# A change to a kernel

A Trainium2 kernel in Tile. Each change is traced through the code before it is run; then its result is given, and at the end why.

## The inputs

From the reference program:

~~~python
D_MODEL = 1024
BATCH = 1
SEQ = 1024
DEPTH = 1
N_RET_HEADS = 4
RET_QK_DIM = 128
RET_V_DIM = 2 * RET_QK_DIM
RET_QK_W = N_RET_HEADS * RET_QK_DIM
RET_V_W = N_RET_HEADS * RET_V_DIM
CHUNK = 128
ROPE_BASE = 10000.0
POOL_WINDOWS = (2, 4, 8, 16)
POOL_GROUPS = len(POOL_WINDOWS)
POOL_GROUP_DIM = 128
POOL_W = POOL_GROUPS * POOL_GROUP_DIM
D_FF = 4 * D_MODEL
IN_COLS = 2 * RET_QK_W + 2 * RET_V_W + POOL_W + 2 * D_MODEL
EPS = 1e-6
kernel_name = "hybrid_retention_pool_gated_block"
_drawn_inputs = setup_inputs
def setup_inputs(seed: int = 0) -> dict:
    key = jax.random.key(seed)
    ks = jax.random.split(key, 16)
    L = DEPTH
    f32 = jnp.float32
    def nrm(k, shape, fan_in):
        return jax.random.normal(k, shape, f32) * (fan_in ** -0.5)
    def gain(k, shape):
        return 1.0 + 0.02 * jax.random.normal(k, shape, f32)
    return {
        "x": jax.random.normal(ks[0], (BATCH, SEQ, D_MODEL), f32),
        "ln_mix": gain(ks[1], (L, D_MODEL)),
        "w_in": nrm(ks[2], (L, D_MODEL, IN_COLS), D_MODEL),
        "b_gate": 0.02 * jax.random.normal(ks[3], (L, 2 * D_MODEL), f32),
        "gn_gain": gain(ks[4], (L, RET_V_W)),
        "w_ret_up": nrm(ks[5], (L, RET_V_W, D_MODEL), RET_V_W),
        "pool_w": nrm(ks[6], (L, POOL_GROUPS, POOL_GROUP_DIM, POOL_GROUP_DIM), POOL_GROUP_DIM),
        "pool_scale": gain(ks[7], (L, POOL_W)),
        "w_pool_up": nrm(ks[8], (L, POOL_W, D_MODEL), POOL_W),
        "w_o": nrm(ks[9], (L, D_MODEL, D_MODEL), D_MODEL),
        "ln_mlp": gain(ks[10], (L, D_MODEL)),
        "w_up": nrm(ks[11], (L, D_MODEL, D_FF), D_MODEL),
        "w_down": nrm(ks[12], (L, D_FF, D_MODEL), D_FF),
        "ln_final": gain(ks[13], (D_MODEL,)),
    }
def setup_inputs(seed=0):
    import zlib
    import numpy as np
    out = dict(_drawn_inputs(seed))
    spreads = {}
    factors = {'ln_mix': 3.295,
     'b_gate': 8.0,
     'gn_gain': 30.74,
     'pool_scale': 23.947,
     'ln_mlp': 12.996,
     'ln_final': 7.477}
    for name, (base, spread) in spreads.items():
        noise = np.random.default_rng([zlib.crc32(name.encode()), seed]).standard_normal(out[name].shape)
        drawn = base * np.exp(spread * noise) if base else spread * noise
        out[name] = __import__('jax').numpy.asarray(drawn.astype(out[name].dtype))
    for name, factor in factors.items():
        out[name] = (out[name] * factor).astype(out[name].dtype)
    return out
~~~

## The kernel

This version passes the check below.

~~~python
from contextlib import ExitStack
import numpy as np
import concourse.bass as bass
import concourse.tile as tile
from concourse import mybir
from concourse._compat import with_exitstack
from concourse.masks import make_identity
F32 = mybir.dt.float32
F32R = mybir.dt.float32r
AF = mybir.ActivationFunctionType
ALU = mybir.AluOpType
PSUM = bass.MemoryType.PSUM
P = 128
D = 1024
S = 1024
KT = D // P
TT = S // P
HALF = 512
NH = 4
DK = 128
DV = 256
CH = 128
WINDOWS = (2, 4, 8, 16)
DFF = 4096
NF = DFF // P
NJ = NF // 2
NLAST = 4
BUILD = ((0,), (1,), (2, 3), ())
BESIDE = {
    1: ("pool", 0), 3: ("pool", 1), 4: ("ret", 0), 5: ("pool", 2),
    6: ("ret", 1), 7: ("pool", 3), 8: ("ret", 2), 9: ("ret", 3),
}
EPS = 1e-6
GAMMA = [1.0 - 2.0 ** (-5.0 - h) for h in range(NH)]
V_LNM, V_GNG, V_BG, V_PSC, V_LNL, V_LNF, V_N = 0, 8, 16, 32, 36, 44, 52
@with_exitstack
def block_kernel(ctx: ExitStack, tc: tile.TileContext, a: dict, out: bass.AP):
    nc = tc.nc
    ctx.enter_context(nc.allow_low_precision("float32 operands are carried as exact pairs"))
    consts = ctx.enter_context(tc.tile_pool(name="consts", bufs=1))
    apool = ctx.enter_context(tc.tile_pool(name="apool", bufs=1))
    wpool = ctx.enter_context(tc.tile_pool(name="wpool", bufs=4))
    rpool = ctx.enter_context(tc.tile_pool(name="rpool", bufs=2))
    stat = ctx.enter_context(tc.tile_pool(name="stat", bufs=2))
    pmm = ctx.enter_context(tc.tile_pool(name="pmm", bufs=5, space=PSUM))
    paux = ctx.enter_context(tc.tile_pool(name="paux", bufs=3, space=PSUM))
    nc.scalar.preload_act_table_set("sigmoid_and_others")
    idle = apool.tile([P, HALF], mybir.dt.bfloat16, tag="a", name="idle", bufs=5)
    nc.vector.memset(idle, 0.0)
    awake = pmm.tile([P, HALF], F32, tag="mm", name="awake")
    for i in range(12):
        nc.tensor.matmul(awake, idle[:, :P], idle, start=True, stop=True)
    ident = consts.tile([P, P], F32, name="ident")
    make_identity(nc, ident)
    ones = consts.tile([P, 2], F32, name="ones")
    nc.gpsimd.memset(ones, 1.0)
    nhalf = consts.tile([P, 4], F32, name="nhalf")
    nc.gpsimd.memset(nhalf, -0.5)
    vec = consts.tile([P, V_N], F32, name="vec")
    decays = consts.tile([P, 3, NH], F32, name="decays")
    mask = consts.tile([P, NH, CH], F32, tag="mask", name="mask")
    corr = consts.tile([P, 4, 16], F32, name="corr")
    BUFS = {"h": 16, "r": 16, "a": 5, "e": 4}
    def a_tile(tag, name, dtype=F32, shape=(P, S)):
        return apool.tile(list(shape), dtype, tag=tag, name=name, bufs=BUFS[tag])
    def pair_tile(tag, name):
        return a_tile(tag, name, F32R, (P, 2, HALF))
    def mm_bank(name):
        return pmm.tile([P, HALF], F32, tag="mm", name=name)
    def aux_bank(name):
        return paux.tile([P, HALF], F32, tag="aux", name=name)
    def w_tile(name, dtype=F32R):
        return wpool.tile([P, 2 * S], dtype, tag="w", name=name)
    def load_raw(src, name):
        raw = rpool.tile([P, S], F32, tag="raw", name=f"raw_{name}")
        nc.sync.dma_start(raw, src)
        return raw
    def split_weights(raw, hi, lo, on_vector=False):
        if on_vector:
            nc.vector.tensor_copy(hi, raw)
        else:
            nc.scalar.activation(hi, raw, AF.Copy)
        nc.vector.tensor_tensor(lo, raw, hi.bitcast(F32), ALU.subtract)
    def load_split(src, hi, lo, name):
        split_weights(load_raw(src, name), hi, lo)
    def load_piece(src, name, cols=P, raw=None, on_vector=False):
        w = w_tile(name)
        raw = raw if raw is not None else load_raw(src, name)
        split_weights(raw, w[:, :S], w[:, S:], on_vector)
        return w.rearrange("p (s k j) -> p s k j", s=2, j=cols)
    def load_wide(src, name, raws=None):
        whi, wlo = w_tile(name + "_hi"), w_tile(name + "_lo")
        for i in range(2):
            sl = slice(i * S, (i + 1) * S)
            raw = raws[i] if raws else load_raw(src[i], f"{name}_{i}")
            split_weights(raw, whi[:, sl], wlo[:, sl])
        return [w.rearrange("p (k j) -> p k j", j=256) for w in (whi, wlo)]
    PASSES = ((0, 0), (0, 1), (1, 0))
    def product(ps, nk, stationary, moving):
        n = nk * len(PASSES)
        i = 0
        for k in range(nk):
            for sa, sb in PASSES:
                nc.tensor.matmul(
                    ps, stationary(k, sa), moving(k, sb), start=i == 0, stop=i == n - 1
                )
                i += 1
    def feature_major(ps, w, x, half, nk=KT, j0=0):
        product(
            ps, nk,
            lambda k, s: w[:, s, k, j0 : j0 + P],
            lambda k, s: x[k][half][:, s, :],
        )
    def split_pair(dst, src):
        nc.scalar.activation(dst[:, 0, :], src, AF.Copy)
        nc.vector.tensor_tensor(dst[:, 1, :], src, dst[:, 0, :].bitcast(F32), ALU.subtract)
    def split_scaled(dst, ps, scale):
        nc.scalar.activation(dst[:, 0, :], ps, AF.Copy, scale=scale)
        nc.vector.scalar_tensor_tensor(
            dst[:, 1, :], ps, scale, dst[:, 0, :].bitcast(F32), ALU.mult, ALU.subtract
        )
    def rstd_of(ssq, name, n):
        tag = f"rstd_{name}" if name[0] == "a" else "rstd"
        rstd = stat.tile([P, n], F32, tag=tag, name=f"rstd_{name}")
        if name[0] == "z":
            nc.scalar.activation(rstd, ssq, AF.Copy, scale=1.0 / D, bias=EPS)
        else:
            nc.vector.tensor_scalar(rstd, ssq, 1.0 / D, EPS, ALU.mult, ALU.add)
        nc.gpsimd.tensor_tensor(rstd, rstd, nhalf[:, :n], ALU.pow)
        return rstd
    def spread(rstd, n, name):
        ps = aux_bank(f"spread_{name}")
        for t in range(n):
            nc.tensor.transpose(
                ps[:, t * P : (t + 1) * P], rstd[:, t : t + 1].to_broadcast([P, P]), ident
            )
        return ps[:, : n * P]
    def token_rstd(sums, name):
        n = sums[0].shape[1] // P
        ps = aux_bank(f"sums_{name}")
        for t in range(n):
            for i, part in enumerate(sums):
                nc.tensor.matmul(
                    ps[:, t : t + 1], part[:, t * P : (t + 1) * P], ones[:, :1],
                    start=i == 0, stop=i == len(sums) - 1,
                )
        return spread(rstd_of(ps[:, :n], name, n), n, name)
    dram = ctx.enter_context(tc.tile_pool(name="dram", bufs=1, space=bass.MemoryType.DRAM))
    def dram_tile(name, shape):
        return dram.tile(list(shape), F32, name=name)
    def pair_dram(name, n):
        return dram_tile(name, (n, P, 2, HALF))
    def store_pair(dst, t):
        nc.gpsimd.dma_start(dst, t.bitcast(F32))
    def load_pair(t, src):
        nc.sync.dma_start(t.bitcast(F32), src)
    B11, B21, B22, T1, T2, T3, T4 = range(7)
    def seven(name, src, moving, done, late=False, after=None, tags="a"):
        raw = w_tile(f"raw_{name}", F32)
        nc.sync.dma_start(raw, src)
        raw = raw.rearrange("p (b j) -> p b j", b=4)
        a11, a12, a22, a21 = (raw[:, i, :] for i in range(4))
        tmp = w_tile(f"tmp_{name}", F32).rearrange("p (b j) -> p b j", b=4)
        p1, u2, u4, s3 = (tmp[:, i, :] for i in range(4))
        s1, s2, s4 = a21, a11, a12
        ws = {}
        def stationary(x, src, *adds):
            for dst, u, v in adds:
                nc.vector.tensor_tensor(dst, u, v, ALU.add)
            ws[x] = pair_tile(tags[len(ws) % len(tags)], f"w{x}_{name}")
            split_pair(ws[x], src)
        def mult(ps, x, ks=range(4), start=True):
            for k in ks:
                for n, (sa, sb) in enumerate(PASSES):
                    nc.tensor.matmul(
                        ps, ws[x][:, sa, k * P : (k + 1) * P], moving[x][k][:, sb, :],
                        start=start and k == 0 and n == 0, stop=k == 3 and n == 2,
                        skip_group_check=not start,
                    )
        X, Y = mm_bank(f"ps_X{name}"), aux_bank(f"ps_Y{name}")
        Z, V = mm_bank(f"ps_Z{name}"), mm_bank(f"ps_V{name}")
        groups = {
            B11: (X, (a11,)),
            T2: (Y, (s2, (s3, a11, a21), (s1, a21, a22), (s2, s1, a11))),
            T1: (Z, (s1,)),
            T3: (V, (s3,)),
        }
        rest = range(4)
        if late:
            rest = (3,)
            for x, (ps, made) in groups.items():
                stationary(x, *made)
                mult(ps, x, range(3))
        def opening(x):
            ps, made = groups[x]
            if not late:
                stationary(x, *made)
            mult(ps, x, rest)
        def closing(ps, x, *made):
            stationary(x, *made)
            mult(ps, x, start=False)
        opening(B11)
        nc.scalar.activation(p1, X, AF.Copy)
        opening(T2)
        nc.vector.tensor_tensor(u2, p1, Y, ALU.subtract)
        closing(X, B21, a12)
        done(0, 0, X)
        if after:
            after()
        opening(T1)
        nc.vector.tensor_tensor(u4, u2, Z, ALU.add)
        opening(T3)
        done(1, 1, V, u4)
        closing(Z, B22, s4, (s4, a12, s2))
        done(0, 1, Z, u2)
        closing(V, T4, a22)
        done(1, 0, V, u2)
    def moving_blocks(lo, hi):
        l0, l1 = lo[:, :HALF], lo[:, HALF:]
        h0, h1 = hi[:, :HALF], hi[:, HALF:]
        yield B11, l0
        nc.vector.tensor_tensor(l0, l0, l1, ALU.subtract)
        yield T1, l0
        nc.vector.tensor_tensor(l1, h1, l1, ALU.subtract)
        yield T3, l1
        yield B22, h1
        nc.vector.tensor_tensor(h1, h1, l0, ALU.add)
        yield T2, h1
        yield B21, h0
        nc.vector.tensor_tensor(h0, h1, h0, ALU.subtract)
        yield T4, h0
    xT = a["xT"].rearrange("(k p) t -> p k t", p=P)
    hT = [[None, None] for _ in range(KT)]
    nc.scalar.dma_start(vec, a["vec"])
    raw_q = rpool.tile([P, S], F32, tag="raw", name="raw_w_qT0")
    xt = [[None] * (KT // 2) for _ in range(2)]
    def load_xT(half, pairs=range(KT // 2)):
        for kp in pairs:
            xt[half][kp] = a_tile("r", f"xT{half}_{kp}", shape=(P, 2, HALF))
            nc.sync.dma_start(
                xt[half][kp], xT[:, 2 * kp : 2 * kp + 2, half * HALF : (half + 1) * HALF]
            )
    xs = []
    def load_x(half):
        for t in range(4 * half, 4 * half + 4):
            xs.append(a_tile("r", f"x_{t}"))
            nc.sync.dma_start(xs[t], a["x"][t * P : (t + 1) * P, :])
    xt[0][0] = a_tile("r", "xT0_0", shape=(P, 2, HALF))
    nc.sync.dma_start(raw_q[:, :HALF], a["w_fm"][0][:, :HALF])
    nc.scalar.dma_start(xt[0][0][:, 0, :], xT[:, 0, :HALF])
    nc.sync.dma_start(xt[0][0][:, 1, :], xT[:, 1, :HALF])
    load_xT(0, (1,))
    nc.sync.dma_start(raw_q[:, HALF:], a["w_fm"][0][:, HALF:])
    raw_k = load_raw(a["w_fm"][4], "w_kT0")
    load_xT(0, (2, 3))
    load_xT(1)
    R1 = a_tile("a", "R1")
    load_x(0)
    cosT, sinT = a_tile("r", "cosT"), a_tile("r", "sinT")
    nc.sync.dma_start(cosT, a["cosT"])
    nc.sync.dma_start(sinT, a["sinT"])
    raw_q1 = load_raw(a["w_fm"][1], "w_qT1")
    load_x(1)
    raw_v = [load_raw(a["w_v"][0][0], "w_v0_0")]
    raw_v.append(load_raw(a["w_v"][0][1], "w_v0_1"))
    for t, name in ((mask, "mask"), (decays, "decays"), (corr, "corr")):
        nc.sync.dma_start(t, a[name])
    def gained_half(half, ks=range(KT)):
        for k in ks:
            hT[k][half] = pair_tile("h", f"hT{k}_{half}")
            split_scaled(
                hT[k][half], xt[half][k // 2][:, k % 2, :], vec[:, V_LNM + k : V_LNM + k + 1]
            )
    w_q = w_tile("w_qT0").rearrange("p (s n) -> p s n", s=2)
    for sl in (slice(0, HALF), slice(HALF, S)):
        split_weights(raw_q[:, sl], w_q[:, 0, sl], w_q[:, 1, sl], on_vector=True)
        if sl.start == 0:
            gained_half(0, range(4))
    w_first = {"qT0": w_q.rearrange("p s (k j) -> p s k j", j=P)}
    w_first["kT0"] = load_piece(None, "w_kT0", raw=raw_k)
    gained_half(0, range(4, KT))
    gained_half(1)
    w_first["qT1"] = load_piece(None, "w_qT1", raw=raw_q1)
    rstd1 = []
    for half in range(2):
        sl = slice(half * HALF, (half + 1) * HALF)
        ssq = stat.tile([P, 4], F32, tag="ssq", name=f"ssq_a{half}")
        for t in range(4):
            xh = xs[half * 4 + t]
            nc.scalar.activation(xh, xh, AF.Square, accum_out=ssq[:, t : t + 1])
        rstd1.append(rstd_of(ssq, f"a{half}", 4))
        nc.vector.tensor_copy(R1[:, sl], spread(rstd1[half], 4, f"a{half}"))
        nc.vector.tensor_tensor(cosT[:, sl], cosT[:, sl], R1[:, sl], ALU.mult)
        nc.vector.tensor_tensor(sinT[:, sl], sinT[:, sl], R1[:, sl], ALU.mult)
    def rotary(*wanted):
        ws, dsts = {}, {}
        for col, name in wanted:
            w = w_first.pop(name, None)
            ws[name] = w if w is not None else load_piece(a["w_fm"][col], f"w_{name}")
            dsts[name] = a_tile("r", name)
        order = [(name, half) for half in range(2) for _, name in wanted]
        for name, half in order:
            dst = dsts[name]
            sl = slice(half * HALF, (half + 1) * HALF)
            ps = mm_bank(f"ps_{name}_{half}")
            feature_major(ps, ws[name], hT, half)
            tmp = a_tile("r", f"rot_{name}_{half}", shape=(P, HALF))
            nc.vector.tensor_tensor(dst[:, sl], ps, cosT[:, sl], ALU.mult)
            nc.vector.tensor_tensor(tmp[64:, :], ps[:64, :], sinT[:64, sl], ALU.mult)
            nc.vector.tensor_tensor(tmp[:64, :], ps[64:, :], sinT[64:, sl], ALU.mult)
            nc.vector.tensor_tensor(dst[:, sl], dst[:, sl], tmp, ALU.add)
        return [dsts[name] for _, name in wanted]
    def values(h):
        w = load_wide(a["w_v"][h], f"w_v{h}", raw_v if h == 0 else None)
        v = []
        for pr in range(TT // 2):
            vt = a_tile("r", f"v{h}_{pr}", F32R, (P, 2, 2, DV))
            ps = mm_bank(f"ps_v{h}_{pr}")
            half = pr // 2
            for i in range(2):
                c0 = (pr % 2 * 2 + i) * P
                product(
                    ps[:, i * DV : (i + 1) * DV], KT,
                    lambda k, s: hT[k][half][:, s, c0 : c0 + P],
                    lambda k, s: w[s][:, k, :],
                )
            for i in range(2):
                t = pr % 2 * 2 + i
                split_scaled(
                    vt[:, :, i, :], ps[:, i * DV : (i + 1) * DV], rstd1[half][:, t : t + 1]
                )
            v.append(vt)
        return v
    def exact(ps, lhs, rhs, start=True, stop=True):
        for n, (sa, sb) in enumerate(PASSES):
            nc.tensor.matmul(
                ps, lhs(sa), rhs(sb), start=start and n == 0, stop=stop and n == len(PASSES) - 1
            )
    retn_dram = dram_tile("retn_dram", (KT, P, S))
    def retain(h, qT, kT, v):
        kz, scm = [], []
        for half in range(2):
            ps = aux_bank(f"ps_kt{h}_{half}")
            for t in range(4):
                c = half * 4 + t
                nc.tensor.transpose(
                    ps[:, t * CH : (t + 1) * CH], kT[:, c * CH : (c + 1) * CH], ident
                )
            kz.append(pair_tile("r", f"kz{h}_{half}"))
            split_scaled(kz[half], ps, decays[:, 0, h : h + 1])
            ps = aux_bank(f"ps_s{h}_{half}")
            for t in range(4):
                c = half * 4 + t
                sl = slice(c * CH, (c + 1) * CH)
                nc.tensor.matmul(
                    ps[:, t * CH : (t + 1) * CH], kT[:, sl], qT[:, sl], start=True, stop=True
                )
            pc = ps.rearrange("p (c i) -> p c i", i=CH)
            nc.vector.tensor_tensor(
                pc, pc, mask[:, h : h + 1, :].to_broadcast([P, 4, CH]), ALU.mult
            )
            scm.append(pair_tile("r", f"scm{h}_{half}"))
            split_pair(scm[half], ps)
        def chunk(pairs, c):
            return lambda s: pairs[c // 4][:, s, c % 4 * CH : (c % 4 + 1) * CH]
        def v_of(c):
            return lambda s: v[c // 2][:, s, c % 2, :]
        qp = [pair_tile("r", f"qp{h}_{i}") for i in range(2)]
        for i in range(2):
            split_pair(qp[i], qT[:, i * HALF : (i + 1) * HALF])
        st = a_tile("r", f"st{h}", shape=(P, 4, DV))
        sp = []
        decay = float(GAMMA[h] ** CH)
        for pr in range(4):
            ps = aux_bank(f"ps_kv{h}_{pr}")
            sp.append(a_tile("r", f"sp{h}_{pr}", F32R, (P, 2, 2, DV)))
            for c in range(pr * 2, min(pr * 2 + 2, TT - 1)):
                i = c % 2
                pc = ps[:, i * DV : (i + 1) * DV]
                exact(pc, chunk(kz, c), v_of(c))
                new = st[:, c % 4, :]
                if c == 0:
                    nc.vector.tensor_copy(new, pc)
                else:
                    nc.vector.scalar_tensor_tensor(
                        new, st[:, (c - 1) % 4, :], decay, pc, ALU.mult, ALU.add
                    )
                split_pair(sp[pr][:, :, i, :], new)
        def st_of(c):
            return lambda s: sp[(c - 1) // 2][:, s, (c - 1) % 2, :]
        rn = []
        for half in range(2):
            rt = a_tile("a", f"rn{h}_{half}", shape=(P, 4, DV))
            bst = stat.tile([P, 4, 6], F32, tag="bst", name=f"bst{h}_{half}", bufs=2)
            mv = stat.tile([P, 4, 2], F32, tag="mv", name=f"mv{h}_{half}", bufs=2)
            rs = stat.tile([P, 4], F32, tag="rs", name=f"rs{h}_{half}", bufs=2)
            for pr in range(2):
                ps = aux_bank(f"ps_ret{h}_{half}_{pr}")
                for i in range(2):
                    c = half * 4 + pr * 2 + i
                    pc = ps[:, i * DV : (i + 1) * DV]
                    exact(pc, chunk(scm, c), v_of(c), stop=c == 0)
                    if c > 0:
                        exact(pc, chunk(qp, c), st_of(c), start=False)
                nc.scalar.activation(
                    rt[:, 2 * pr : 2 * pr + 2, :].rearrange("p c e -> p (c e)"), ps, AF.Copy
                )
            for t in range(4):
                nc.vector.bn_stats(bst[:, t, :], rt[:, t, :])
                nc.vector.bn_aggr(mv[:, t, :], bst[:, t, :])
            nc.vector.tensor_scalar(
                rs, mv[:, :, 1], decays[:, 2, h : h + 1], EPS, ALU.mult, ALU.add
            )
            nc.gpsimd.tensor_tensor(rs, rs, nhalf, ALU.pow)
            nc.vector.tensor_scalar(rs, rs, decays[:, 1, h : h + 1], None, ALU.mult)
            nb = stat.tile([P, 4], F32, tag="nb", name=f"nb{h}_{half}", bufs=2)
            nc.vector.scalar_tensor_tensor(nb, mv[:, :, 0], -1.0, rs, ALU.mult, ALU.mult)
            for t in range(4):
                nc.scalar.activation(
                    rt[:, t, :], rt[:, t, :], AF.Identity,
                    bias=nb[:, t : t + 1], scale=rs[:, t : t + 1],
                )
            rn.append(rt)
        return rn
    def transposed(h, rn):
        for e in range(2):
            dst = a_tile("a", f"retn{h}_{e}")
            for half in range(2):
                ps = aux_bank(f"ps_rt{h}_{e}_{half}")
                for t in range(4):
                    nc.tensor.transpose(
                        ps[:, t * P : (t + 1) * P], rn[half][:, t, e * P : (e + 1) * P], ident
                    )
                nc.scalar.activation(dst[:, half * HALF : (half + 1) * HALF], ps, AF.Copy)
            nc.gpsimd.dma_start(retn_dram[2 * h + e], dst)
    ORDER = (B11, T2, T1, T3, B21, B22, T4)
    hx_dram = pair_dram("hx_dram", 28)
    def mixed_blocks(k):
        blocks = []
        for f in (k, k + 4):
            xf = a_tile("e", f"xf{f}")
            nc.gpsimd.dma_start(xf, a["xT"][f * P : (f + 1) * P, :])
            nc.vector.scalar_tensor_tensor(
                xf, xf, vec[:, V_LNM + f : V_LNM + f + 1], R1, ALU.mult, ALU.mult
            )
            blocks.append(xf)
        for x, src in moving_blocks(*blocks):
            t = pair_tile("e", f"hs{x}_{k}")
            split_pair(t, src)
            store_pair(hx_dram[4 * ORDER.index(x) + k], t)
    q, k, v = [None] * NH, [None] * NH, [None] * NH
    q[0], k[0] = rotary((0, "qT0"), (NH, "kT0"))
    (q[1],) = rotary((1, "qT1"))
    v[0] = values(0)
    for h in range(NH):
        n = h + 1
        if n < NH:
            if n > 1:
                (q[n],) = rotary((n, f"qT{n}"))
            (k[n],) = rotary((NH + n, f"kT{n}"))
        rn = retain(h, q[h], k[h], v[h])
        if n < NH:
            transposed(h, rn)
        if n < NH:
            v[n] = values(n)
        for i in BUILD[h]:
            mixed_blocks(i)
    yp_dram = pair_dram("yp_dram", 8)
    u_dram = dram_tile("u_dram", (4, P, S))
    def pool_input(g):
        w = load_piece(a["w_fm"][8 + g], f"w_pu{g}")
        u = a_tile("e", f"u{g}")
        for half in range(2):
            sl = slice(half * HALF, (half + 1) * HALF)
            ps = mm_bank(f"ps_pu{g}_{half}")
            feature_major(ps, w, hT, half)
            nc.vector.tensor_tensor(u[:, sl], ps, R1[:, sl], ALU.mult)
        nc.gpsimd.dma_start(u_dram[g], u)
    def pool(g):
        win = WINDOWS[g]
        cur = u = load_raw(u_dram[g], f"u{g}")
        two = [a_tile("e", f"win{g}_{i}") for i in range(min(2, win // 2))]
        step = 1
        while step < win:
            nx = two[(step.bit_length() - 1) % 2]
            nc.vector.tensor_copy(nx[:, :step], cur[:, :step])
            nc.vector.tensor_tensor(nx[:, step:], cur[:, step:], cur[:, : S - step], ALU.add)
            cur = nx
            step *= 2
        nc.vector.tensor_tensor(cur[:, :16], cur[:, :16], corr[:, g, :], ALU.mult)
        nc.vector.scalar_tensor_tensor(cur, cur, 1.0 / win, u, ALU.mult, ALU.subtract)
        pw = consts.tile([P, 2, P], F32R, tag="mask", name=f"pw{g}")
        pw_raw = rpool.tile([P, P], F32, tag="raw", name=f"pw_raw{g}")
        nc.sync.dma_start(pw_raw, a["pool_w"][:, g * P : (g + 1) * P])
        split_pair(pw, pw_raw)
        for half in range(2):
            pooled = pair_tile("e", f"pooled{g}_{half}")
            split_pair(pooled, cur[:, half * HALF : (half + 1) * HALF])
            ps = aux_bank(f"ps_pw{g}_{half}")
            exact(ps, lambda s: pw[:, s, :], lambda s: pooled[:, s, :])
            dst = pair_tile("e", f"yps{g}_{half}")
            split_scaled(dst, ps, vec[:, V_PSC + g : V_PSC + g + 1])
            store_pair(yp_dram[2 * g + half], dst)
    hx = [[None] * 4 for _ in range(7)]
    for g in range(4):
        pool_input(g)
    for i, x in enumerate(ORDER):
        for k in range(4):
            hx[x][k] = pair_tile("h" if x in (B11, B21, B22) else "r", f"hx{x}_{k}")
            load_pair(hx[x][k], hx_dram[4 * i + k])
    transposed(NH - 1, rn)
    ret_dram = dram_tile("ret_dram", (KT, P, S))
    sg_dram = dram_tile("sg_dram", (2 * KT, P, S))
    gng = stat.tile([P, 2, KT], F32, tag="gng", name="gng", bufs=1)
    for m in range(2):
        nc.vector.tensor_scalar(
            gng[:, m, :], vec[:, V_GNG : V_GNG + KT], -1.0 if m else 1.0, None, ALU.mult
        )
    def mixer_unit(i, late=False, after=None):
        swish = i < 4
        f0 = i if swish else (i - 4) // 4 * KT + i % 4
        tiles = (f0, f0 + 4)
        o = [a_tile("h", f"mx{i}_{f}") for f in tiles]
        if swish:
            for m, f in enumerate(tiles):
                nc.gpsimd.dma_start(o[m], retn_dram[f])
        left = [2, 2]
        def done(m, half, ps, add=None):
            sl = slice(half * HALF, (half + 1) * HALF)
            dst, f = o[m][:, sl], tiles[m]
            sign = -1.0 if m else 1.0
            y = ps
            if swish:
                t = rpool.tile([P, 2, HALF], F32, tag="raw", name=f"sw{f}_{half}")
                z, sig = t[:, 0, :], t[:, 1, :]
            else:
                z = dst
            if add is not None:
                nc.vector.tensor_tensor(z, add, ps, ALU.add)
                y = z
            if swish:
                nc.scalar.activation(sig, y, AF.Sigmoid, scale=sign)
                nc.vector.scalar_tensor_tensor(
                    dst, dst, gng[:, m, f : f + 1], sig, ALU.mult, ALU.mult
                )
                nc.vector.tensor_tensor(dst, dst, y, ALU.mult)
            else:
                nc.scalar.activation(
                    dst, y, AF.Sigmoid, scale=sign, bias=vec[:, V_BG + f : V_BG + f + 1]
                )
            left[m] -= 1
            if not left[m]:
                nc.gpsimd.dma_start(ret_dram[f] if swish else sg_dram[f], o[m])
        seven(f"mx{i}", a["w_mix"][i], hx, done, late=late, after=after)
    rx_dram = pair_dram("rx_dram", 28)
    rx = [[None] * 4 for _ in range(7)]
    def ret_blocks(k):
        blocks = []
        for f in (k, k + 4):
            r = rpool.tile([P, S], F32, tag="raw", name=f"r{f}")
            nc.sync.dma_start(r, ret_dram[f])
            blocks.append(r)
        for x, src in moving_blocks(*blocks):
            t = pair_tile("e", f"rs{x}_{k}")
            split_pair(t, src)
            store_pair(rx_dram[4 * ORDER.index(x) + k], t)
    def load_rx():
        for i, x in enumerate(ORDER):
            for k in range(4):
                rx[x][k] = pair_tile("h" if x in (B11, T1, B22) else "r", f"rx{x}_{k}")
                load_pair(rx[x][k], rx_dram[4 * i + k])
    for i in range(12):
        mixer_unit(i, late=i == 0, after=load_rx if i == 11 else None)
        if i in BESIDE:
            step, n = BESIDE[i]
            (pool if step == "pool" else ret_blocks)(n)
    m_dram = dram_tile("m_dram", (KT, P, S))
    def ret_unit(i, after=None):
        tiles = (i, i + 4)
        o = [a_tile("h", f"m{f}") for f in tiles]
        for m, f in enumerate(tiles):
            nc.gpsimd.dma_start(o[m], sg_dram[f])
        left = [2, 2]
        def done(m, half, ps, add=None):
            dst, y = o[m][:, half * HALF : (half + 1) * HALF], ps
            if add is not None:
                y = rpool.tile([P, HALF], F32, tag="raw", name=f"yr{tiles[m]}_{half}")
                nc.vector.tensor_tensor(y, add, ps, ALU.add)
            nc.vector.scalar_tensor_tensor(
                dst, y, -1.0 if m else 1.0, dst, ALU.mult, ALU.mult
            )
            left[m] -= 1
            if not left[m]:
                nc.gpsimd.dma_start(m_dram[tiles[m]], o[m])
        seven(f"ret{i}", a["w_ret"][i], rx, done, late=i == 0, after=after)
    ypT = []
    def load_pooled():
        for i in range(8):
            y = pair_tile("r", f"ypT{i}")
            load_pair(y, yp_dram[i])
            ypT.append(y)
    for i in range(4):
        ret_unit(i, after=load_pooled if i == 3 else None)
    ypT = [ypT[i : i + 2] for i in range(0, 8, 2)]
    mixT = []
    for f in range(KT):
        if f % 2 == 0:
            w = load_piece(a["w_pool"][f // 2], f"w_po{f}", cols=256)
        sm = w_tile(f"sm{f}", F32).rearrange("p (i t) -> p i t", i=2)
        nc.sync.dma_start(sm[:, 0, :], sg_dram[KT + f])
        nc.sync.dma_start(sm[:, 1, :], m_dram[f])
        pairs = []
        for half in range(2):
            y, m = (sm[:, i, half * HALF : (half + 1) * HALF] for i in range(2))
            ps = mm_bank(f"ps_yp{f}_{half}")
            feature_major(ps, w, ypT, half, nk=4, j0=(f % 2) * P)
            nc.vector.tensor_tensor(y, y, ps, ALU.mult)
            nc.vector.tensor_tensor(m, m, y, ALU.add)
            dst = pair_tile("h", f"mixT{f}_{half}")
            split_pair(dst, m)
            pairs.append(dst)
        mixT.append(pairs)
    x1_dram = dram_tile("x1_dram", (KT, P, S))
    act_dram = [dram_tile(f"act_dram{i}", (NJ, P, 2, HALF)) for i in range(3)]
    act_dram.append(dram_tile("act_dram3", (NJ, P, HALF)))
    sums2 = a_tile("a", "sums2", shape=(P, 2, HALF))
    def add_squares(sums, src, first, name, spare=None):
        if first:
            nc.scalar.activation(sums, src, AF.Square)
        else:
            sq = (spare or mm_bank)(f"sq_{name}")[:, : src.shape[1]]
            nc.scalar.activation(sq, src, AF.Square)
            nc.vector.tensor_tensor(sums, sums, sq, ALU.add)
    h2 = [[None] * 4 for _ in range(7)]
    for k in range(4):
        x1, gained = {}, {}
        order = [(f, half) for f in (k, k + 4) for half in range(2)]
        if k == 3:
            order = [(f, half) for half in range(2) for f in (k, k + 4)]
        ws = {}
        for f, half in order:
            if f not in ws:
                x1[f] = a_tile("a", f"x1_{f}")
                nc.gpsimd.dma_start(x1[f], a["xT"][f * P : (f + 1) * P, :])
                ws[f] = load_piece(a["w_o"][f], f"w_o{f}")
                gained[f] = a_tile("r", f"gained{f}")
            sl = slice(half * HALF, (half + 1) * HALF)
            ps = mm_bank(f"ps_o{f}_{half}")
            feature_major(ps, ws[f], mixT, half)
            nc.vector.tensor_tensor(x1[f][:, sl], x1[f][:, sl], ps, ALU.add)
            add_squares(sums2[:, half, :], x1[f][:, sl], f == 0, f"{f}_{half}")
            nc.scalar.activation(
                gained[f][:, sl], x1[f][:, sl], AF.Copy,
                scale=vec[:, V_LNL + f : V_LNL + f + 1],
            )
        for f in (k, k + 4):
            nc.gpsimd.dma_start(x1_dram[f], x1[f])
        for x, src in moving_blocks(gained[k], gained[k + 4]):
            h2[x][k] = pair_tile("r" if k < 2 else "h", f"mv{x}_{k}")
            split_pair(h2[x][k], src)
    R2 = a_tile("a", "R2")
    for half in range(2):
        sl = slice(half * HALF, (half + 1) * HALF)
        nc.vector.tensor_copy(R2[:, sl], token_rstd([sums2[:, half, :]], f"b{half}"))
    def up(j):
        o = [a_tile(t, f"act{i}_{j}", shape=(P, 2, HALF)) for i, t in enumerate("rrhh")]
        b11, t2, b21, t1, t3, b22, t4 = (o[i // 2][:, i % 2, :] for i in range(7))
        R = [R2[:, :HALF], R2[:, HALF:]]
        def squared_relu(dst, src, half, op):
            nc.vector.scalar_tensor_tensor(dst, src, 0.0, R[half], op, ALU.mult)
            nc.scalar.activation(dst, dst, AF.Square)
        def done(m, half, ps, add=None):
            dst = ((b11, t3), (b21, b22))[m][half]
            if add is not None:
                nc.vector.tensor_tensor(dst, add, ps, ALU.add)
            squared_relu(dst, ps if add is None else dst, half, ALU.min if m else ALU.max)
            if (m, half) == (0, 1):
                nc.vector.tensor_tensor(t1, b11, t3, ALU.subtract)
                nc.vector.tensor_tensor(t3, b22, t3, ALU.subtract)
                nc.vector.tensor_tensor(t2, b22, t1, ALU.add)
                nc.gpsimd.dma_start(act_dram[0][j], o[0])
                nc.gpsimd.dma_start(act_dram[2][j], o[2])
            if (m, half) == (1, 0):
                nc.vector.tensor_tensor(t4, t2, b21, ALU.subtract)
                nc.gpsimd.dma_start(act_dram[1][j], o[1])
                nc.gpsimd.dma_start(act_dram[3][j], t4)
        seven(
            f"up{j}", a["w_up"][j], h2, done, late=j == 0,
            after=begin_down if j == NJ - 1 else None, tags="ae",
        )
    outT = out.rearrange("(f p) t -> f p t", p=P)
    UNITS = range(4)
    T0, TH = slice(0, HALF), slice(HALF, S)
    x1 = [None] * KT
    def load_x1(i):
        t = w_tile(f"x1b_{i}", F32).rearrange("p (h t) -> p h t", h=2)
        nc.vector.tensor_copy(t[:, :, :1], pu[i][:, 1:, :1].to_broadcast([P, 2, 1]))
        for h in range(2):
            x1[i + 4 * h] = t[:, h, :]
            nc.sync.dma_start(t[:, h, :], x1_dram[i + 4 * h])
    def load_row(j, name):
        t = a_tile("r", name)
        nc.sync.dma_start(t, a["w_down"][j * P : (j + 1) * P, :])
        return t[:, :HALF], t[:, HALF:]
    halves = {}
    def load_half(j, c, name):
        if j % 2 == 0:
            halves[c] = a_tile("r", f"{name}_{j}", shape=(P, 2, HALF))
            for i in range(2):
                nc.sync.dma_start(
                    halves[c][:, i, :],
                    a["w_down"][(j + i) * P : (j + i + 1) * P, c * HALF : (c + 1) * HALF],
                )
        return halves[c][:, j % 2, :]
    def load_act(i, j):
        t = a_tile("r", f"ad{i}_{j}", shape=(P, 2, HALF))
        nc.sync.dma_start(t, act_dram[i][j])
        return t[:, 0, :], t[:, 1, :]
    def row_sums(j, name):
        t = rpool.tile([P, 2, HALF], F32, tag="raw", name=f"{name}{j}")
        return t[:, 0, :], t[:, 1, :]
    def pair(src, name):
        t = pair_tile("h", name)
        split_pair(t, src)
        return t
    def add(dst, x, y):
        nc.vector.tensor_tensor(dst, x, y, ALU.add)
    def operands_a(j):
        (a11, a21), a22 = load_row(j, f"wa_lo{j}"), load_half(j + NJ, 1, "wa_hi")
        b11, t2 = load_act(0, j)
        first = pair(a11, f"da11_{j}"), pair(b11, f"db11_{j}")
        s1, s2 = row_sums(j, "sa")
        add(s1, a21, a22)
        add(s2, s1, a11)
        return first, (pair(s2, f"ds2_{j}"), pair(t2, f"dt2_{j}"))
    def operands_b(j):
        (a12, a22), a21 = load_row(j + NJ, f"wb_hi{j}"), load_half(j, 1, "wb_lo")
        b21, t1 = load_act(1, j)
        first = pair(a12, f"da12_{j}"), pair(b21, f"db21_{j}")
        s1, _ = row_sums(j, "sb")
        add(s1, a21, a22)
        return first, (pair(s1, f"ds1_{j}"), pair(t1, f"dt1_{j}"))
    def operands_c(j):
        (a11, a21), (a12, a22) = load_row(j, f"wc_lo{j}"), load_row(j + NJ, f"wc_hi{j}")
        t3, b22 = load_act(2, j)
        s3, s4 = row_sums(j, "sc")
        add(s3, a11, a21)
        first = pair(s3, f"ds3_{j}"), pair(t3, f"dt3_{j}")
        add(s4, a12, a22)
        add(s4, s4, s3)
        return first, (pair(s4, f"ds4_{j}"), pair(b22, f"db22_{j}"))
    t4s = {}
    def operands_d(j):
        a22 = load_half(j + NJ, 1, "wd_hi")
        if j % 2 == 0:
            t4s[0] = a_tile("r", f"ad3_{j}", shape=(P, 2, HALF))
            for i in range(2):
                nc.sync.dma_start(t4s[0][:, i, :], act_dram[3][j + i])
        return ((pair(a22, f"da22_{j}"), pair(t4s[0][:, j % 2, :], f"dt4_{j}")),)
    plan = [(ops, j) for ops in (operands_a, operands_b, operands_c, operands_d) for j in range(NJ)]
    ready = []
    def prepare(n):
        while len(ready) < min(n, len(plan)):
            ops, j = plan[len(ready)]
            ready.append(ops(j))
    def begin_down():
        prepare(2)
    for j in range(NJ):
        up(j)
    def step(banks, wx, j, start=True, units=UNITS, c0=0, n=HALF):
        w, x = wx
        for i in units:
            for m, (sa, sb) in enumerate(PASSES):
                nc.tensor.matmul(
                    banks[i][:, c0 : c0 + n], w[:, sa, i * P : (i + 1) * P],
                    x[:, sb, c0 : c0 + n],
                    start=start and j == 0 and m == 0, stop=j == NJ - 1 and m == 2,
                    skip_group_check=not start,
                )
    def four(name, tag="mm"):
        first = [mm_bank(f"{name}0")]
        return first + [(mm_bank if tag == "mm" else aux_bank)(f"{name}{i}") for i in range(1, 4)]
    sums_all = a_tile("a", "sums3")
    def spare(name):
        return a_tile("h", name, shape=(P, HALF))
    def run(n, j, first, second=None, start=(True, True)):
        prepare(n + 3)
        for banks, wx, st in zip((first, second), ready[n], start):
            step(banks, wx, j, start=st)
        ready[n] = None
    def sweep(s, *args, then=None, **kw):
        for j in range(NJ):
            run(s * NJ + j, j, *args, **kw)
            if then:
                then(j)
    X, Y = four("ps_dnX"), four("ps_dnY", "aux")
    sweep(0, X, Y)
    pu = [a_tile("a", f"pu{i}", shape=(P, 2, HALF)) for i in UNITS]
    p1, u2 = [t[:, 0, :] for t in pu], [t[:, 1, :] for t in pu]
    u4s = [a_tile("e", f"u4_{i}", shape=(P, 2, HALF)) for i in range(2)]
    u4 = [u4s[i // 2][:, i % 2, :] for i in UNITS]
    for i in UNITS:
        nc.scalar.activation(p1[i], X[i], AF.Copy)
    for i in UNITS:
        nc.vector.tensor_tensor(u2[i], p1[i], Y[i], ALU.subtract)
    Z = four("ps_dnZ", "aux")
    def residual(j):
        if j % 2 == 0 and j < 8:
            load_x1(j // 2)
        if j % 2 == 1 and 2 < j < 11:
            i = j // 2 - 1
            add(x1[i][:, TH], x1[i][:, TH], u2[i])
            y = x1[i + 4][:, T0]
            nc.vector.tensor_tensor(y, y, u2[i], ALU.subtract)
    sweep(1, X, Z, start=(False, True), then=residual)
    for i in UNITS:
        add(x1[i][:, T0], x1[i][:, T0], X[i])
    V = four("ps_dnV")
    for i in UNITS:
        add(u4[i], u2[i], Z[i])
    def second_residual(j):
        if j < 4:
            add_squares(sums_all[:, T0], x1[j][:, T0], j == 0, f"z0_{j}", spare)
            y = x1[j + 4][:, TH]
            nc.vector.tensor_tensor(y, y, u4[j], ALU.subtract)
    sweep(2, V, Z, start=(True, False), then=second_residual)
    for i in UNITS:
        y = x1[i + 4][:, TH]
        nc.vector.tensor_tensor(y, y, V[i], ALU.subtract)
    for i in UNITS:
        add(x1[i][:, TH], x1[i][:, TH], Z[i])
    for f in range(KT):
        add_squares(sums_all[:, TH], x1[f][:, TH], f == 0, f"z1_{f}", spare)
    gained = {}
    def gain(f, tokens):
        half, i = tokens is TH, f // 2
        if f % 2 == 0:
            gained[half, i] = a_tile("r", f"o{int(half)}_{i}", shape=(P, 2, HALF))
        nc.scalar.activation(
            gained[half, i][:, f % 2, :], x1[f][:, tokens], AF.Copy,
            scale=vec[:, V_LNF + f : V_LNF + f + 1],
        )
    def finish(i, t0, n, R3):
        o = gained[t0 >= HALF, i][:, :, t0 % HALF : t0 % HALF + n]
        nc.vector.tensor_tensor(
            o, o, R3.rearrange("p (o t) -> p o t", o=1).to_broadcast([P, 2, n]), ALU.mult
        )
        nc.sync.dma_start(
            outT[2 * i : 2 * i + 2, :, t0 : t0 + n].rearrange("f p t -> p f t"), o
        )
    def normalize(j):
        if j < 4:
            gain(2 * j, TH)
            gain(2 * j + 1, TH)
        if j == 3:
            R3 = token_rstd([sums_all[:, TH]], "z1")
            for i in UNITS:
                finish(i, HALF, HALF, R3)
        if 4 <= j < 8:
            gain(j - 4, T0)
    for j in range(NJ - NLAST):
        run(3 * NJ + j, j, V, start=(False,))
        normalize(j)
    prepare(len(plan))
    def last(i, c0, n):
        for j in range(NJ - NLAST, NJ):
            step(V, ready[3 * NJ + j][0], j, start=False, units=(i,), c0=c0, n=n)
        y = x1[i + 4][:, c0 : c0 + n]
        nc.vector.tensor_tensor(y, y, V[i][:, c0 : c0 + n], ALU.subtract)
    for c0 in (0, 256):
        c = slice(c0, c0 + 256)
        for i in UNITS:
            last(i, c0, 256)
            x = x1[i + 4][:, c]
            sq = spare(f"sq_z0_{i + 4}_{c0}")[:, :256]
            nc.scalar.activation(sq, x, AF.Square)
            if i < 3:
                add(sums_all[:, c], sums_all[:, c], sq)
            f = i + 4
            if f % 2 == 0 and c0 == 0:
                gained[False, f // 2] = a_tile("r", f"o0_{f // 2}", shape=(P, 2, HALF))
            nc.scalar.activation(
                gained[False, f // 2][:, f % 2, c], x, AF.Copy,
                scale=vec[:, V_LNF + f : V_LNF + f + 1],
            )
        ps = token_rstd([sums_all[:, c], sq], f"z0_{c0}")
        for i in UNITS:
            finish(i, c0, 256, ps)
def _tables():
    f32 = np.float32
    half = DK // 2
    inv = (f32(10000.0) ** (-np.arange(half, dtype=f32) * f32(2.0) / f32(DK))).astype(f32)
    ang = (np.arange(S, dtype=f32)[:, None] * inv[None, :]).astype(np.float64)
    cos, sin = np.cos(ang).T, np.sin(ang).T
    cosT = np.concatenate([cos, cos], 0).astype(f32)
    sinT = np.concatenate([sin, -sin], 0).astype(f32)
    mask = np.zeros((P, NH, CH), np.float64)
    decays = np.zeros((P, 3, NH), np.float64)
    i = np.arange(CH, dtype=np.float64)
    for h, g in enumerate(GAMMA):
        mask[:, h] = np.where(i[None, :] >= i[:, None], g ** -(i[:, None] + 1.0), 0.0)
        xi = g ** (i + 1.0) * DK ** -0.5
        decays[:, 0, h] = g ** (CH - 1.0 - i)
        decays[:, 1, h] = xi
        decays[:, 2, h] = xi * xi
    corr = np.ones((P, 4, 16), f32)
    for g, w in enumerate(WINDOWS):
        for t in range(w):
            corr[:, g, t] = w / (t + 1.0)
    return {
        "cosT": cosT, "sinT": sinT, "mask": mask.astype(f32),
        "decays": decays.astype(f32), "corr": corr,
    }
def _pieces(w, cols):
    k, n = w.shape[0] // P, w.shape[1] // cols
    return np.ascontiguousarray(
        w.reshape(k, P, n, cols).transpose(2, 1, 0, 3)
    )
def _wide(w):
    n = w.shape[1] // 256
    return np.ascontiguousarray(
        w.reshape(2, 4, P, n, 256).transpose(3, 0, 2, 1, 4).reshape(n, 2, P, S)
    )
def _units(w, first, second):
    k = w.reshape(2, 4, P, -1, P)
    blocks = [k[0][..., first, :], k[1][..., first, :], k[1][..., second, :], k[0][..., second, :]]
    return np.ascontiguousarray(np.stack(blocks).transpose(3, 2, 0, 1, 4)).reshape(-1, P, 2 * S)
def _columns(v):
    return np.asarray(v).reshape(-1, P).T
def kernel(**inputs):
    import concourse.bacc as bacc
    from concourse.bass_utils import run_bass_kernel_spmd as run
    i = {k: np.asarray(v) for k, v in inputs.items()}
    w_in = i["w_in"][0]
    fm = np.concatenate([w_in[:, :1024], w_in[:, 2048:]], axis=1)
    arrays = {
        "x": i["x"][0],
        "vec": np.concatenate(
            [_columns(i[n][0]) for n in ("ln_mix", "gn_gain", "b_gate", "pool_scale", "ln_mlp")]
            + [_columns(i["ln_final"])],
            axis=1,
        ),
        "xT": i["x"][0].T,
        "w_fm": _pieces(
            np.concatenate([fm[:, :1024], fm[:, 2048:2560]], axis=1), P
        ).reshape(-1, P, S),
        "w_mix": np.concatenate(
            [_units(fm[:, n * P : (n + KT) * P], np.arange(4), np.arange(4, 8)) for n in (8, 20, 28)]
        ),
        "w_v": _wide(w_in[:, 1024:2048]),
        "w_ret": _units(i["w_ret_up"][0], np.arange(4), np.arange(4, 8)),
        "pool_w": i["pool_w"][0].transpose(1, 0, 2).reshape(P, -1),
        "w_pool": _pieces(i["w_pool_up"][0], 256).reshape(-1, P, S),
        "w_o": _pieces(i["w_o"][0], P).reshape(-1, P, S),
        "w_up": _units(i["w_up"][0], np.arange(NJ), np.arange(NJ, NF)),
        "w_down": i["w_down"][0],
    }
    arrays.update(_tables())
    arrays = {f"in_{k}_dram": np.ascontiguousarray(v) for k, v in arrays.items()}
    nc = bacc.Bacc("TRN2", target_bir_lowering=False, num_devices=1)
    aps = {
        k[3:-5]: nc.dram_tensor(k, v.shape, mybir.dt.from_np(v.dtype), kind="ExternalInput").ap()
        for k, v in arrays.items()
    }
    out = nc.dram_tensor("out_0_dram", (D, S), F32, kind="ExternalOutput").ap()
    with tile.TileContext(nc, schedule_with_timeline_sim=True) as tc:
        block_kernel(tc, aps, out)
    r = run(nc, [arrays], core_ids=[0])
    return r.results[0]["out_0_dram"].T.reshape(1, S, D)
~~~

## The check

Each version is built for the chip and then run in the instruction-level simulator with its race detector on. The run must end, and the outputs must be finite and agree with the reference within bounds. A version can fail by a data race, a semaphore race, a deadlock, NaN or inf, wrong values, a read of memory that it has not written, or a refusal by the build. The simulator fills memory that was never written with NaN and refuses most reads of bytes that still belong to an earlier tile. Tile gives a tile its slot at its first write; tiles of one tag take their slots in the order in which the code first writes them, while other ready work may be reordered; a deadlock over slots is found when the kernel is built.

## Change 1, to the kernel above

~~~diff
--- before.py
+++ after.py
@@ -439,6 +439,7 @@
         blocks = []
         for f in (k, k + 4):
             xf = a_tile("e", f"xf{f}")
+            nc.vector.tensor_copy(xf[:, :1], R1[:, S - 1 :])
             nc.gpsimd.dma_start(xf, a["xT"][f * P : (f + 1) * P, :])
             nc.vector.scalar_tensor_tensor(
                 xf, xf, vec[:, V_LNM + f : V_LNM + f + 1], R1, ALU.mult, ALU.mult
@@ -506,7 +507,7 @@
         pool_input(g)
     for i, x in enumerate(ORDER):
         for k in range(4):
-            hx[x][k] = pair_tile("h" if x in (B11, B21, B22) else "r", f"hx{x}_{k}")
+            hx[x][k] = pair_tile("rrrrhhh"[i], f"hx{x}_{k}")
             load_pair(hx[x][k], hx_dram[4 * i + k])
     transposed(NH - 1, rn)
     ret_dram = dram_tile("ret_dram", (KT, P, S))
@@ -524,6 +525,9 @@
         if swish:
             for m, f in enumerate(tiles):
                 nc.gpsimd.dma_start(o[m], retn_dram[f])
+        else:
+            for t in o:
+                nc.gpsimd.memset(t[:, :1], 0.0)
         left = [2, 2]
         def done(m, half, ps, add=None):
             sl = slice(half * HALF, (half + 1) * HALF)
@@ -567,7 +571,7 @@
     def load_rx():
         for i, x in enumerate(ORDER):
             for k in range(4):
-                rx[x][k] = pair_tile("h" if x in (B11, T1, B22) else "r", f"rx{x}_{k}")
+                rx[x][k] = pair_tile("errrhhh"[i], f"rx{x}_{k}")
                 load_pair(rx[x][k], rx_dram[4 * i + k])
     for i in range(12):
         mixer_unit(i, late=i == 0, after=load_rx if i == 11 else None)
@@ -594,21 +598,30 @@
                 nc.gpsimd.dma_start(m_dram[tiles[m]], o[m])
         seven(f"ret{i}", a["w_ret"][i], rx, done, late=i == 0, after=after)
     ypT = []
+    w_po, parts = {}, {}
+    def pool_weights(f):
+        w_po[f] = load_piece(a["w_pool"][f // 2], f"w_po{f}", cols=256)
+    def merge_parts(f):
+        parts[f] = w_tile(f"sm{f}", F32).rearrange("p (i t) -> p i t", i=2)
+        nc.sync.dma_start(parts[f][:, 0, :], sg_dram[KT + f])
+        nc.sync.dma_start(parts[f][:, 1, :], m_dram[f])
     def load_pooled():
         for i in range(8):
-            y = pair_tile("r", f"ypT{i}")
+            y = pair_tile("er"[i // 4], f"ypT{i}")
             load_pair(y, yp_dram[i])
             ypT.append(y)
+        pool_weights(0)
+        merge_parts(0)
     for i in range(4):
         ret_unit(i, after=load_pooled if i == 3 else None)
     ypT = [ypT[i : i + 2] for i in range(0, 8, 2)]
     mixT = []
     for f in range(KT):
-        if f % 2 == 0:
-            w = load_piece(a["w_pool"][f // 2], f"w_po{f}", cols=256)
-        sm = w_tile(f"sm{f}", F32).rearrange("p (i t) -> p i t", i=2)
-        nc.sync.dma_start(sm[:, 0, :], sg_dram[KT + f])
-        nc.sync.dma_start(sm[:, 1, :], m_dram[f])
+        if f > 0 and f % 2 == 0:
+            pool_weights(f)
+        if f > 0:
+            merge_parts(f)
+        w, sm = w_po[f - f % 2], parts[f]
         pairs = []
         for half in range(2):
             y, m = (sm[:, i, half * HALF : (half + 1) * HALF] for i in range(2))
~~~

### Trace

1. Hunks in order.
- H1, `mixed_blocks`: adds a VectorE copy of `R1[:, S - 1 :]` into `xf[:, :1]` (tag "e") before the DMA into `xf`.
- H2: `hx` tags become "rrrrhhh" by position in `ORDER`.
- H3, `mixer_unit`: non-swish units get a GpSimd memset of column 0 of both `o` tiles (tag "h").
- H4, `load_rx`: `rx` tags become "errrhhh".
- H5: `ypT` tags become "er"[i // 4]; `pool_weights(0)` and `merge_parts(0)` (tags "w", "raw") move into `load_pooled`, the `after` of `ret_unit(3)`.
- H6: the merge loop takes `w_po[f - f % 2]` and `parts[f]`.

2. H1. `R1[:, 1023:]` is written by `tensor_copy(R1[:, sl], spread(...))` with half 1, earlier in the code. Both operands are SBUF fp32, shape [128, 1]. The DMA then overwrites all of `xf`, a write after a write on one tile, which Tile tracks. The values are unchanged.

3. H2. `ORDER` = (B11, T2, T1, T3, B21, B22, T4). Before: B11, B21, B22 in "h" (12 tiles), 16 in "r". After: B11, T2, T1, T3 in "r" (16), B21, B22, T4 in "h" (12). The counts are equal. The "h" slots hold 16 `hT` tiles, last read by `pool_input(3)`, which precedes the loads. During the mixer units "h" holds 12 `hx` tiles plus 4 slots, two `o` tiles per unit. That fits.

4. H3. Column 0 of `o[m]` is later overwritten by `done(m, 0, ...)`: by the Sigmoid for (0,0), by `tensor_tensor(z, add, ps)` for (1,0). GpSimd on SBUF is legal. The memset moves the first write of both `o` tiles to the start of the unit. With 4 free slots, unit i needs the tiles of unit i-2 released, and their stores to `sg_dram` come earlier in the code. No cycle.

5. H4, tags. B11 goes to "e" (4 of `BUFS["e"]` = 4); T2, T1, T3 to "r" (12); B21, B22, T4 to "h" (12).
- "e": the earlier holders are the `rs` tiles of `ret_blocks(3)` beside unit 9, released after their stores. No "e" tile is made in `mixer_unit` or `ret_unit`, since `seven` there uses `tags="a"`.
- "r": `load_rx` runs in unit 11 after `done(0, 0, X)`. `hx` B11 and T2 are finished, so 8 slots come free. `rx` T1 and T3 partly wait for `hx` T1 and T3, read in `opening(T1)` and `opening(T3)` of unit 11. Those matmuls need nothing from the waiting loads: `raw_mx11` is already loaded and the unit is non-swish.
- "h": `mx11` holds two tiles, already first written by the memset. `hx` B21 is finished, giving 4 slots, and `mx10` gives 2. The other 6 `rx` tiles wait on `hx` B22 and T4 and the `mx11` stores, all of which complete inside unit 11. In the ret units "h" holds 12 `rx` tiles and 4 slots for `m{f}`. The memset is what keeps `o[1]` ahead of the `rx` tiles in the order of first writes.

6. H5, `ypT`. i = 0..3 take "e", held by `rx` B11, whose last read is `opening(B11)` of `ret3`, before `after()`. i = 4..7 take "r", where 12 `rx` tiles leave 4 slots. Both are available. `yp_dram` was written by `pool(0..3)` in the mixer loop.

7. H5, reads moved earlier. `merge_parts(0)` reads `sg_dram[8]` and `m_dram[0]`. `sg_dram[8]`: unit i = 8 has f0 = (4 // 4) * 8 + 0 = 8, stored there. `m_dram[0]`: stored by `ret_unit(0)` with tiles (0, 4). Both are written before `ret_unit(3)` in the code.

8. H5, tag "w", `wpool` with `bufs=4`. How many "w" tiles are live in `ret3` at `after()`?
- `raw_ret3`: written by the DMA, read until `closing(V, T4, a22)`.
- `tmp_ret3`: first written by `activation(p1, X, AF.Copy)`, before `after()`; `u2` is read until `done(1, 0, V, u2)`.
- `w_po0` and `sm0`: the third and fourth tiles.
Their slots are those of `raw_ret2` and `tmp_ret2`, released when `ret2` ends, which does not depend on anything in `ret3`. Four tiles in four slots.

9. Tag "raw", `bufs=2`. `pool_weights(0)` calls `load_raw`, creating `raw_w_po0`. The earlier "raw" tiles are the `yr` tiles of `ret2`; `done(0, 0, X)` has `add` None and makes none. `raw_w_po0` is freed by `split_weights`, which needs the slot of `w_po0`, available by step 8. The `yr` tiles of `ret3` follow: the first takes the other slot, the second the slot freed by the split. Could the sync queue block the load? Even if `raw_w_po0` is issued behind the eight `ypT` loads, these wait only on `opening(B11)` matmuls of `ret3` and free "r" slots. The chain has no return edge.

10. H6, run by hand for "w".
- f = 0: w = `w_po[0]`, sm = `parts[0]`, `j0` = 0.
- f = 1: `sm1` needs a slot held by `raw_ret3` or `tmp_ret3`, freed at the end of `ret3`. It reads `m_dram[1]`. w = `w_po[0]`, `j0` = 128.
- f = 2: `w_po2` takes the other freed slot; `sm2` takes the slot of `sm0`, freed after its `split_pair` calls.
- f = 3: `m_dram[3]` is stored in `ret3`, earlier in the code.
- f = 7: w = `w_po[6]` from `a["w_pool"][3]`, `sg_dram[15]`, `m_dram[7]`.
At most one weight tile and one `sm` tile are needed at a time. The indices match the earlier loop.

11. `mixT` in "h": 16 tiles, needing all `rx` B21, B22, T4 and the `m` tiles released. These end with `ret3`, and `mixT0_0` follows them in the code. Before the change "h" also held 12 `rx` tiles, so the count is still 16 of 16.

12. After the merge loop. `ypT0..3` in "e" are last read at f = 7; the next "e" tiles are the `seven` weights in `up`, much later. In "r", `gained` and `mv` tiles now meet 4 `ypT` tiles instead of 8. All tiles moved between tags are 4 KiB per partition, the size already in those tags, so SBUF use does not grow. PSUM use is untouched.

13. Weighing. No read precedes its writer, no values change, and every tag fits its count. The riskiest new access is the first write of `w_po0` and `sm0` while `raw_ret3` and `tmp_ret3` are live; `wpool` with `bufs=4` closes it, with `tmp_ret3` first written by the `p1` copy ahead of `after()`. The second risk, `rx` waiting for "h" slots in unit 11, is closed by `nc.gpsimd.memset(t[:, :1], 0.0)`. The version should pass; a deadlock found at build is the remaining possibility.

Verdict before the run: it passes the check (chance of passing: 85 in 100).

### Result

The version passed the check. It also gave the right result on a Trainium2 chip.

## Why change 1 passed

A near version deadlocked:

~~~text
DeadlockException: Deadlock detected!
Tile ypT0_5417 (needed by I-5418, InstDMACopy from kernel.py::156) is waiting for a slot of tag 'e' of pool 'apool' (bufs=4); all of that tag's slots are held by rx0_0_4823, rx0_1_4825, rx0_2_4827, rx0_3_4829.
Tile mx11_15_4764 (needed by I-4910, InstTensorTensor from kernel.py::540) is waiting for a slot of tag 'h' of pool 'apool' (bufs=16); all of that tag's slots are held by hx6_0_2940, hx6_1_2942, hx6_2_2944, hx6_3_2946, rx1_0_4855, rx1_1_4857, rx1_2_4859, rx1_3_4861, rx2_0_4863, rx2_1_4865, rx2_2_4867, rx2_3_4869, rx6_0_4871, rx6_1_4873, rx6_2_4875, rx6_3_4877.
[cut]
~~~

From that version to this one:

~~~diff
--- before.py
+++ after.py
@@ -526,4 +526,7 @@
             for m, f in enumerate(tiles):
                 nc.gpsimd.dma_start(o[m], retn_dram[f])
+        else:
+            for t in o:
+                nc.gpsimd.memset(t[:, :1], 0.0)
         left = [2, 2]
         def done(m, half, ps, add=None):
~~~

The tightest place is tag "h" in `mixer_unit(11)`. The rule comes from how Tile allocates: a tile takes its slot at its first write, and tiles of one tag are first written in code order. `load_rx` runs as `after()`, right behind `done(0, 0, X)`, and asks for 12 "h" tiles.

Without the memset, the first write of `o[1]` is `tensor_tensor(z, add, ps)` in `done(1, 1, V, u4)`, behind those loads. The message shows `mx11_15` waiting while `hx6_0..3` and twelve `rx` tiles hold all 16 slots. The `hx6` tiles (T4) are freed only by `closing(V, T4, a22)`. Those matmuls accumulate into bank V, which the stuck add has yet to read, so they cannot run before it and the wait closes on itself; the message is cut before it names the cycle. The `ypT0` wait is a likely consequence, since `ret3` never starts.

`nc.gpsimd.memset(t[:, :1], 0.0)` seats both `o` tiles before `load_rx`, so the last `rx` loads wait instead and are served as unit 11 ends. The message lists rx1, rx2 and rx6 (B21, B22, T4) in "h", matching "errrhhh". The original kernel had no memset, but there `hx` T4 sat in "r", and "h" held `hx` B11, B21 and B22, whose matmuls write only X and Z and so do not wait for the add that reads V.

The trace in hindsight. Step 5 decided it: "The memset is what keeps `o[1]` ahead of the `rx` tiles", and step 13 named the same line as closing the "h" risk. The recount holds: 2 `mx11` tiles, 8 `hx` tiles still live, 6 slots free, 6 `rx` tiles waiting.

No conclusion of a step is false, but two details are loose. Step 4 names stores to `sg_dram`, while units 4 and 5 wait on the tiles of units 2 and 3, which are stored to `ret_dram`. Step 5 has `rx` T1 and T3 partly waiting in "r"; the 8 free slots seat T2 and T1, and only T3 waits, for the slots of `hx` T1.

Step 13 ranked the "w" slots as the riskiest place; the near version's deadlock lies in "h", the risk it placed second. The result settles the remaining doubt about a deadlock at build and confirms that `w_po0` and `sm0` fit beside `raw_ret3` and `tmp_ret3` in four slots. No step rested on left-out lines.

To carry over. When tiles are retagged and prefetched in the middle of a unit, check that every tile of that tag which the unit still has to write gets its first write before the prefetch can fill the slots, or that the slots are freed by work that does not wait for that tile. A one-column memset at the start of the unit can be the line that secures this order.
